# A change to a kernel

A Trainium2 kernel in Tile. Each change is traced through the code before it is run; then its result is given, and at the end why.

## The inputs

From the reference program:

~~~python
D_MODEL = 1024
BATCH = 1
SEQ = 1024
DEPTH = 1
PLE_DIM = 256
EXPAND = 2
D_MIX = EXPAND * D_MODEL
D_HGRN = D_MIX // 2
D_FOX = D_MIX - D_HGRN
HGRN_HEAD_DIM = 128
HGRN_HEADS = D_HGRN // HGRN_HEAD_DIM
FOX_HEAD_DIM = 64
FOX_HEADS = D_FOX // FOX_HEAD_DIM
HGRN_CHUNK = 32
FOX_BLOCK = 128
NORM_EPS = 1e-6
D_IN = 4 * D_HGRN + 4 * D_FOX + FOX_HEADS
SPLIT_POINTS = tuple(D_HGRN * j for j in range(1, 5)) + tuple(4 * D_HGRN + D_FOX * j for j in range(1, 5))
DEPTH_2 = 2
GRID_W = 64
CTX_LEN = 256
N_MIXERS = 2
HEAD_DIM = 64
N_HEADS = D_MODEL // HEAD_DIM
A_KV_HEADS = 4
A_GROUPS = N_HEADS // A_KV_HEADS
A_WINDOW = 128
A_BLOCK = 128
A_INNER = N_HEADS * HEAD_DIM
A_KV_DIM = A_KV_HEADS * HEAD_DIM
A_IN_DIM = 2 * A_INNER + 2 * A_KV_DIM
B_KH_MAX = 8
B_KW = 16
B_QW = 16
B_REG_W = 2 * B_KW
B_INNER = N_HEADS * HEAD_DIM
B_IN_DIM = 4 * B_INNER
ROPE_BASE = 10000.0
LN_EPS = 1e-5
NEG_INF = -1e30
DEEPNORM_ALPHA = (2.0 * DEPTH_2) ** 0.25
N_LAYERS_B = DEPTH_2 // 2
def setup_inputs(seed=0):
    out = dict(first_inputs(seed))
    for name, value in second_inputs(seed + 1).items():
        if name != "x":
            out[name + "_2"] = value
    return out
def setup_inputs(seed=0):
    import zlib
    import numpy as np
    out = dict(_drawn_inputs(seed))
    spreads = {}
    factors = {'b_ada_2': 8.0, 'a_sink_2': 45.56, 'b_rel_bias_2': 4.457, 'ctx_2': 2.828}
    for name, (base, spread) in spreads.items():
        noise = np.random.default_rng([zlib.crc32(name.encode()), seed]).standard_normal(out[name].shape)
        drawn = base * np.exp(spread * noise) if base else spread * noise
        out[name] = __import__('jax').numpy.asarray(drawn.astype(out[name].dtype))
    for name, factor in factors.items():
        out[name] = (out[name] * factor).astype(out[name].dtype)
    return out
~~~

## The kernel

This version passes the check below. Parts that the changes do not touch are left out, as marked.

~~~python
from contextlib import ExitStack
import numpy as np
import concourse.bass as bass
import concourse.tile as tile
from concourse import mybir
from concourse.masks import make_identity
F32 = mybir.dt.float32
F32R = mybir.dt.float32r
BF16 = mybir.dt.bfloat16
I32 = mybir.dt.int32
U32 = mybir.dt.uint32
AF = mybir.ActivationFunctionType
ALU = mybir.AluOpType
AX = mybir.AxisListType
PSUM = bass.MemoryType.PSUM
DRAM = bass.MemoryType.DRAM
P = 128
BIG = 3.0e38
ALPHA = float(4.0 ** 0.25)
# ... lines 20 to 26 stand in the diff
        self.cost, self.fn, self.w = cost, fn, w
def merge(main, fill, span=1.0):
    tm = max(1.0, sum(x.cost for x in main) * span)
    tf = sum(x.cost for x in fill)
    out, i, done, acc = [], 0, 0.0, 0.0
    for it in main:
        while i < len(fill) and done + 0.5 * fill[i].cost <= tf * min(1.0, acc / tm):
            out.append(fill[i])
            done += fill[i].cost
            i += 1
        out.append(it)
        acc += it.cost
    return out + fill[i:]
def mix(items, extra, first=2, step=3):
    out = list(items)
    for x, it in enumerate(extra):
        out.insert(min(first + x * (step + 1), len(out)), it)
    return out
# ... lines 45 to 50 left out
class Kern:
    def __init__(self, tc, ctx, a, out):
# ... lines 53 to 59 left out
        self.drops, self.later, self.late = [], [], 0
# ... lines 61 to 63 left out
        for n, sh in (("lf_d", [8, P, 1024]), ("kk_d", [8, P, 1024]), ("fsum", [16, 1024]), ("y_d", [16, P, 1024]),
# ... lines 65 to 68 left out
            setattr(self, n, self.dram.tile(sh, F32, name=n, tag=n))
    def run(self, items):
        ws = [it.w for it in items if isinstance(it.w, tuple)]
# ... lines 72 to 74 left out
        def load_to(k, must=False):
            nonlocal n_load
            while n_load <= min(k, len(ws) - 1):
                src, c0, ncol, k0, nk = ws[n_load][:5]
                ready = ws[n_load][6] if len(ws[n_load]) > 6 else None
# ... lines 80 to 83 left out
                self.nc.sync.dma_start(
                    out=raw, in_=src[k0 * P:(k0 + nk) * P, c0:c0 + ncol].rearrange("(k p) c -> p k c", p=P))
                W[n_load] = raw
                n_load += 1
        def hi_to(k):
            nonlocal n_hi
            while n_hi <= min(k, n_load - 1):
                if ws[n_hi][5] != "raw":
# ... lines 92 to 96 left out
        def split_to(k):
            nonlocal n_split
            hi_to(k)
            while n_split <= min(k, n_load - 1):
                if ws[n_split][5] != "raw":
# ... lines 102 to 107 left out
        def ahead():
            k = idx + 2 if idx + 2 < len(ws) and ws[idx + 1][5] == "raw" else idx + 1
            return idx if k < len(ws) and ws[k][5] == "late" else k
        for it in items:
# ... lines 112 to 129 left out
            if self.late:
                self.after(self.late, lambda k=ahead(): split_to(k))
# ... lines 132 to 139 left out
            n -= 1
    def after(self, n, fn):
        self.later.append([n, fn])
    def tick(self, it):
        flush = it.w == "flush"
        for x in self.later:
            x[0] -= it.cost > 100
        due = [x for x in self.later if flush or x[0] <= 0]
        self.later = [x for x in self.later if not (flush or x[0] <= 0)]
        for x in due:
            x[1]()
        if flush and self.later:
            self.tick(it)
    def lateness(self, n, pool=0):
        def fn():
            self.late, self.lo_pool = n, pool
        return Item(0, fn)
# ... lines 157 to 173 stand in the diff
        return y
    def split(self, x, hi, lo, eng="pool", lo_eng=None):
        self.split_hi(x, hi, eng)
        (lo_eng or self.nc.vector).tensor_tensor(out=lo, in0=x, in1=hi.bitcast(F32), op=ALU.subtract)
    def split_hi(self, x, hi, eng="pool"):
        if eng == "pool":
            self.nc.gpsimd.tensor_scalar(out=hi, in0=x, scalar1=1.0, scalar2=0.0, op0=ALU.mult, op1=ALU.add)
        else:
            self.nc.scalar.activation(out=hi, in_=x, func=AF.Copy)
    def evac_split(self, ps, hi, lo, scale):
        nc = self.nc
        nc.scalar.activation(out=hi, in_=ps, func=AF.Identity, scale=scale)
        nc.vector.scalar_tensor_tensor(out=lo, in0=ps, scalar=scale, in1=hi.bitcast(F32),
                                       op0=ALU.mult, op1=ALU.subtract)
    def mm3(self, ps, pairs, first=True, last=True):
        nc = self.nc
        n = len(pairs)
        for i, (ah, al, bh, bl) in enumerate(pairs):
            nc.tensor.matmul(out=ps, lhsT=ah, rhs=bh, start=(first and i == 0), stop=False)
            nc.tensor.matmul(out=ps, lhsT=ah, rhs=bl, start=False, stop=False)
# ... lines 194 to 202 left out
    def proj(self, src, c0, chunks, evac, tag="pz"):
        st = {}
        out = []
        for ci, (t0, n) in enumerate(chunks):
            for part in range(4):
                def fn(w=None, ci=ci, t0=t0, n=n, part=part):
# ... lines 209 to 212 left out
                    wh, wl = st["w"]
                    self.mm3(st["pz"], [(wh[:, k, :], wl[:, k, :]) + self.ucols(k, t0, n)
# ... lines 215 to 217 left out
                w = (src, c0, P, 0, 8, "split") if ci == 0 and part == 0 else None
                out.append(Item(6 * max(107, n * 0.422), fn, w))
        return out
    def stream(self, src, c0, nk, xT, toks, consume, alloc=None):
        st = {}
        out = []
        for k0 in range(0, nk, 2):
            for x, t in enumerate(toks):
                def fn(w=None, k0=k0, x=x, t=t):
# ... lines 227 to 230 left out
                    wh, wl = st["w"]
                    self.mm3(st[t], [xT(k0 + k, t) + (wh[:, k, :], wl[:, k, :]) for k in range(2)],
# ... lines 233 to 235 left out
                out.append(Item(6 * 217, fn, (src, c0, 512, k0, 2, "split") if x == 0 else None))
        return out
    def silu_gate(self, pz, sg):
        nc = self.nc
        nc.scalar.activation(out=sg, in_=pz, func=AF.Tanh, scale=0.5)
        nc.vector.scalar_tensor_tensor(out=sg, in0=sg, scalar=1.0, in1=pz, op0=ALU.add, op1=ALU.mult)
    def pools(self, *specs):
        st = ExitStack()
        return [st.enter_context(self.tc.tile_pool(name=n, bufs=b)) for n, b in specs], st.close
    def phase_f(self):
# ... lines 246 to 248 left out
        (sb, s1, sm), close = self.pools(("fs", 2), ("fc", 1), ("fm", 2))
# ... lines 250 to 255 left out
        def load_x(ts):
            for t in ts:
# ... lines 258 to 261 left out
        def norm(ts):
            ss = sm.tile([P, 4], F32, name="ss", tag="ss")
            for j, t in enumerate(ts):
                sq = s1.tile([P, 1024], BF16, name="sq", tag="sq", bufs=2)
                nc.scalar.activation(out=sq, in_=xs[t], func=AF.Square, accum_out=ss[:, j:j + 1])
            n = len(ts)
            r = self.rsqrt(sm, ss[:, 0:n], n, 1.0 / 1024, 1e-6, f"n{n}r")
            for j, t in enumerate(ts):
                x = xs[t]
                if j % 2 == 0:
                    nc.vector.tensor_scalar_mul(out=x, in0=x, scalar1=r[:, j:j + 1])
                else:
                    nc.scalar.activation(out=x, in_=x, func=AF.Copy, scale=r[:, j:j + 1])
# ... lines 275 to 280 left out
        def lower():
# ... lines 282 to 285 left out
            nc.vector.tensor_tensor(out=le, in0=le, in1=l1m, op=ALU.mult)
# ... lines 287 to 312 left out
        def f_fox():
# ... lines 314 to 317 left out
            def setup():
                nc.sync.dma_start(out=wz, in_=w_in[:, 8192:8208].rearrange("(k p) c -> p k c", p=P))
                nc.gpsimd.memset(zero, 0.0)
                for w_ in (wzh, wzl):
                    nc.gpsimd.tensor_scalar(out=w_, in0=zero.rearrange("p (k c) -> p k c", k=8), scalar1=1.0,
                                            scalar2=0.0, op0=ALU.mult, op1=ALU.add)
# ... lines 324 to 336 left out
            def post():
# ... lines 338 to 341 left out
                nc.vector.tensor_tensor_scan(out=ze, data0=zf, data1=zero[0:16, :], initial=0.0, op0=ALU.add,
                                             op1=ALU.add)
# ... lines 344 to 347 left out
        def values(c0, dst, th, ch):
            def consume(t, acc):
                vs = sb.tile([P, 512], F32, name="vs", tag="vs")
                nc.scalar.activation(out=vs, in_=acc, func=AF.Copy)
                nc.sync.dma_start(out=dst[t * P:(t + 1) * P, ch * 512:(ch + 1) * 512], in_=vs)
            return self.stream(w_in, c0 + ch * 512, 8, lambda k, t: self.ucols(k, t * P, P),
# ... lines 354 to 368 left out
        vals = [values(c0, dst, th, ch) for c0, dst in ((2048, self.vh_d), (6144, self.vx_d))
                for th in range(2) for ch in range(2)]
        fox_setup, fox, fox_post = f_fox()
        items = [Item(0, start), Item(0, lambda: norm((0, 1))), Item(0, None, "next"),
                 Item(0, lambda: norm((2, 3))), Item(0, lambda: load_x((4, 5, 6, 7)))]
        items += [Item(436, lambda k=k: transp(0, k)) for k in range(8)]
        items += vals[0][:2] + [Item(0, lambda: norm((4, 5, 6, 7))), Item(0, load_small)]
# ... lines 376 to 395 left out
    def phase_h(self):
# ... lines 397 to 399 left out
        def start():
# ... lines 401 to 414 left out
            for i in range(2):
                at.append(s1.tile([P, 4, P], F32, name="at", tag=f"at{i}"))
                kl.append({64: s1.tile([P, 4, 64], F32, name="kl64", tag=f"kl64_{i}")})
                for h in (32, 16, 8, 4, 2):
                    kl[i][h] = s1.tile([P, 512], F32, name=f"kl{h}", tag=f"kl{h}_{i}")
            d.update(sb=sb, gnh=gnh, msk=msk, mdi=mdi, rs=rs, at=at, kl=kl, qq={}, sg={}, V={}, g={})
# ... lines 421 to 424 left out
        def load_v(h):
            d["V"][h] = d["sb"].tile([P, 8, P], F32, name="V", tag="V")
            nc.sync.dma_start(out=d["V"][h], in_=self.vh_d[:, h * P:(h + 1) * P].rearrange("(t p) c -> p t c", p=P))
        def q_evac(h):
            def evac(pz, t0, n):
                t = d["sb"].tile([P, 4, 192], F32, name="qq", tag=f"qq{t0}")
                nc.scalar.activation(out=t[:, :, 64:192], in_=pz.rearrange("p (c t) -> p c t", c=4),
                                     func=AF.Copy, scale=float(P) ** -0.5)
# ... lines 433 to 436 left out
                t = d["sb"].tile([P, 512], F32, name="sg", tag=f"sg{t0}")
# ... lines 438 to 480 left out
        items = [Item(0, start), Item(0, lambda: load_v(0)), Item(0, groups[0]["load"])]
# ... lines 482 to 484 left out
        items += [Item(0, lambda: clear(1)), self.lateness(K['lh'])]
        for h in range(8):
# ... lines 487 to 494 left out
            items += merge(main[h], fill, K['sh'] if h < 7 else K['sh7'])
# ... lines 496 to 498 left out
    def hgrn_group(self, d, g):
# ... lines 500 to 509 left out
        def prep_st():
# ... lines 511 to 513 left out
            for c in (P, 32):
                nc.vector.tensor_tensor_scan(out=s[f"b{c}"], data0=d["rs"][c], data1=s["lf"], initial=0.0,
                                             op0=ALU.mult, op1=ALU.add)
# ... lines 517 to 520 left out
            nc.gpsimd.tensor_tensor(out=ke, in0=ke, in1=c4(s["kk"]), op=ALU.mult)
        def prep_level(lv):
# ... lines 523 to 526 left out
            sh = [P, 4, 64 // lv, lv]
            e = sb.tile([P, 512], F32, name="e", tag="e", bufs=3)
            ev = e.rearrange("p (c b two h) -> p c b two h", c=4, two=2, h=lv)
            r = b[:, :, :, 0, lv - 1:lv].to_broadcast(sh)
# ... lines 531 to 539 left out
            eng.tensor_tensor(out=ko, in0=ev[:, :, :, 0, :], in1=kv[:, :, :, 0, :], op=ALU.mult)
            ql = s[f"ql{lv}"] = sb.tile([P, 4, 64], F32, name="ql", tag="ql", bufs=5)
            qv = qq[:, :, 64:192].rearrange("p c (b two h) -> p c b two h", two=2, h=lv)
            nc.gpsimd.tensor_tensor(out=ql.rearrange("p c (b h) -> p c b h", h=lv), in0=ev[:, :, :, 1, :],
                                    in1=qv[:, :, :, 1, :], op=ALU.mult)
        def prep_l1():
# ... lines 546 to 550 left out
            nc.gpsimd.tensor_tensor(
                out=qq[:, :, 0:64], in0=e,
                in1=qq[:, :, 64:192].rearrange("p c (b two) -> p c b two", two=2)[:, :, :, 1], op=ALU.mult)
        def prep_q0():
# ... lines 555 to 558 left out
            nc.gpsimd.tensor_tensor(out=q0, in0=q0, in1=d["qq"][g][:, :, 64:192], op=ALU.mult)
# ... lines 560 to 567 left out
        def st2():
            V = d["V"][h]
            ds = self.bank("tr", [P, 4, P])
            for c in range(4):
                nc.tensor.matmul(out=ds[:, c, :], lhsT=s["kts"][:, c, :], rhs=V[:, hf * 4 + c, :], start=True,
                                 stop=True)
            Ss = d["sb"].tile([P, 4, P], F32, name="Ss", tag="Ss")
            prev = d["g"][g - 1]["states"][4] if hf else None
            s["states"] = [prev]
            for c in range(4):
                if prev is None:
                    nc.vector.tensor_copy(out=Ss[:, c, :], in_=ds[:, c, :])
                else:
                    nc.vector.scalar_tensor_tensor(out=Ss[:, c, :], in0=prev, scalar=s["ebl"][:, c, :],
                                                   in1=ds[:, c, :], op0=ALU.mult, op1=ALU.add)
                prev = Ss[:, c, :]
                s["states"].append(prev)
# ... lines 585 to 602 left out
        def level1():
            at = d["at"][g % 2]
            k4, qq = c4(s["kk"]), d["qq"][g]
            for c2 in range(2):
# ... lines 607 to 610 left out
                a2 = at[:, c2 * 2:c2 * 2 + 2, :]
                nc.vector.copy_predicated(
                    out=a2, mask=d["mdi"].rearrange("p (o t) -> p o t", o=1).to_broadcast([P, 2, P]),
                    data=sc[:, :, 64:192])
                nc.vector.copy_predicated(
                    out=a2.rearrange("p c (b two) -> p c b two", two=2)[:, :, :, 1],
                    mask=d["msk"][:, 5, :].rearrange("p (o t) -> p o t", o=1).to_broadcast([P, 2, 64]),
                    data=sc[:, :, 0:64])
        def out():
            sb, V = d["sb"], d["V"][h]
            at = d["at"][g % 2]
            o = self.bank("ov", [P, 4, P])
            for c in range(4):
                st = s["states"][c]
                nc.tensor.matmul(out=o[:, c, :], lhsT=at[:, c, :], rhs=V[:, hf * 4 + c, :], start=True,
                                 stop=(st is None))
                if st is not None:
                    nc.tensor.matmul(out=o[:, c, :], lhsT=s["q0"][:, c, :], rhs=st, start=False, stop=True)
            ss = sb.tile([P, 4], F32, name="ss", tag="ss")
            sq = sb.tile([P, 4, P], BF16, name="sq", tag="sq", bufs=1)
            for c in range(4):
                nc.scalar.activation(out=sq[:, c, :], in_=o[:, c, :], func=AF.Square, accum_out=ss[:, c:c + 1])
            r = self.rsqrt(sb, ss, 4, 1.0 / P, 1e-6, "hr", True)
            on = s["on"] = sb.tile([P, 4, P], F32, name="on", tag="on", bufs=1)
            def scale():
                for c in range(4):
                    nc.scalar.activation(out=on[:, c, :], in_=o[:, c, :], func=AF.Copy, scale=r[:, c:c + 1])
            self.drops.append(scale)
        def out_t():
            ot = self.bank("tr", [P, 4, P])
            for c in range(4):
                nc.tensor.transpose(ot[:, c, :], s["on"][:, c, :], self.ident)
            y = d["sb"].tile([P, 512], F32, name="y", tag="y")
            nc.vector.scalar_tensor_tensor(out=y, in0=ot.rearrange("p c t -> p (c t)"), scalar=d["gnh"][:, h:h + 1],
                                           in1=d["sg"][g], op0=ALU.mult, op1=ALU.mult)
# ... lines 646 to 653 left out
    def stages(self, high, low, done, lag):
        def first():
            high(0)
            self.after(1, lambda: (high(1), low(0)))
            self.after(2, lambda: (low(1), done()))
        if lag:
            self.after(lag, first)
        else:
            first()
# ... lines 663 to 687 left out
    def split_q(self, src, qs, done, views=((lambda t: t, lambda t: t),), lag=0):
# ... lines 689 to 693 left out
        def low(e):
            for vs, vd in views:
                nc.vector.scalar_tensor_tensor(out=vd(qs[e][rows[1 - e]]), in0=vs(src[rows[e]]), scalar=0.125,
                                               in1=vd(qs[e][rows[e]]).bitcast(F32), op0=ALU.mult, op1=ALU.subtract)
# ... lines 698 to 701 left out
    def soft(self, sb, L, parts, init, extra=0):
# ... lines 703 to 705 left out
        for i, (S, b, w) in enumerate(parts):
            nc.vector.tensor_tensor_reduce(out=L[:, n:n + w], in0=S, in1=b, scale=-1.0, scalar=init,
                                           op0=ALU.add, op1=ALU.min, accum_out=m[:, i:i + 1])
# ... lines 709 to 717 left out
    def attend(self, units, finish, seg):
# ... lines 719 to 721 left out
        segs = [[] for _ in range(n // seg)]
# ... lines 723 to 769 left out
    def phase_x(self):
# ... lines 771 to 782 left out
        def load(j):
            sb = d["sb"]
            d["V"][j] = sb.tile([P, 8, P], F32, name="V", tag="V")
# ... lines 786 to 800 left out
                q = [d["sb"].tile([P, 512], F32R, name=f"q{i}", tag=f"q{i}", bufs=3) for i in range(2)]
# ... lines 802 to 805 left out
                t = d["sb"].tile([P, 512], F32, name="sg", tag="sg", bufs=3)
# ... lines 807 to 825 left out
                L = d["sb"].tile([P, 1024], F32, name="L", tag="L", bufs=ATT_LAG)
                return L, self.soft(d["sb"], L, parts, BIG)
            def out():
                if qq == 3:
                    d["ov"] = self.bank("ov", [P, 4, P])
                return d["ov"][:, qq, :]
# ... lines 832 to 844 left out
        items = [Item(0, None, "next"), Item(0, start), Item(0, lambda: load(0))]
# ... lines 846 to 887 left out
        self.mod = [cp.tile([P, 24, 2], F32, name=f"mod{l}", tag=f"mod{l}") for l in range(2)]
# ... lines 889 to 905 left out
    def ada_items(self, l, c):
        nc, a, cp = self.nc, self.a, self.const
        st = {}
        def mul(w):
# ... lines 910 to 915 left out
            st["mc"] = cp.tile([P, P], F32, name="mc", tag="mc")
            nc.scalar.activation(out=st["mc"], in_=pm, func=AF.Copy)
        def post():
            mc = st["mc"]
            pt = self.bank("pz", [P, P])
            nc.tensor.transpose(pt, mc, self.ident)
            m = self.mod[l][:, c, :]
            nc.vector.tensor_reduce(out=m, in_=pt.rearrange("p (g r) -> p r g", g=4)[:, 0:2, :], axis=AX.X,
                                    op=ALU.add)
            nc.vector.tensor_scalar(out=m, in0=m, scalar1=self.ba[l][:, c:c + 1],
                                    scalar2=(1.0 if 8 <= c < 16 else 0.0), op0=ALU.add, op1=ALU.add)
        def gates():
            pt = self.bank("pz", [P, P])
            nc.tensor.transpose(pt[0:16, :], self.mod[l][:, 16:24, :].rearrange("p k r -> p (k r)"), self.ident)
            gt = cp.tile([P, P], F32, name="gt", tag="mc")[0:16]
# ... lines 931 to 957 left out
    def phase_o(self):
        nc, a = self.nc, self.a
        d = {}
        def start():
            (vp,), self.close_va = self.pools(("av", 1),)
            self.rot = [vp.tile([P, 1024], F32, name=n, tag=n) for n in ("cos", "sin")]
            self.VA = vp.tile([P, 10, 256], F32, name="V", tag="V")
            (sb, s1), d["close"] = self.pools(("os", 2), ("o1", 1))
# ... lines 966 to 975 left out
            pr = d["sb"].tile([P, 4, 256], F32, name="pr", tag="pr", bufs=1)
# ... lines 977 to 985 left out
        def w_out(th, ch):
# ... lines 987 to 989 left out
            def consume(t, acc):
                h = d["h1"][th][t][:, ch * 512:(ch + 1) * 512]
                nc.vector.tensor_tensor(out=h, in0=h, in1=acc, op=ALU.add)
            it = self.stream(a["w_out"][0], ch * 512, 16,
                             lambda k, t: tuple(self.Y[th][p][k // 4][:, k % 4, t * P:(t + 1) * P] for p in range(2)),
                             range(4), consume)
            for t in range(4 if ch == 0 else 0):
# ... lines 997 to 1005 left out
        def gate(th, ch):
            gs = {}
            def consume(t, acc):
                g = gs[t] = d["sb"].tile([P, 512], F32, name="g", tag="g", bufs=4)
                nc.scalar.activation(out=g, in_=acc, func=AF.Tanh, scale=0.5)
            it = self.stream(a["w_ple_gate"][0], ch * 512, 8,
                             lambda k, t: tuple(d["H"][p][:, k, t * P:(t + 1) * P] for p in range(2)),
                             range(4), consume)
            def ple(w):
                wh, wl = w
                for t in range(4):
                    pl = self.bank("pz", [P, 512])
                    self.mm3(pl, [tuple(d["pt"][p][:, k, t * P:(t + 1) * P] for p in range(2))
                                  + (wh[:, k, :], wl[:, k, :]) for k in range(2)])
                    h, g = d["h1"][th][t], gs.pop(t)
                    hs = h[:, ch * 512:(ch + 1) * 512]
                    nc.vector.scalar_tensor_tensor(out=g, in0=g, scalar=1.0, in1=pl, op0=ALU.add, op1=ALU.mult)
                    nc.vector.scalar_tensor_tensor(out=hs, in0=g, scalar=0.5, in1=hs, op0=ALU.mult, op1=ALU.add)
            return it, Item(5200, ple, (a["w_ple"][0], ch * 512, 512, 0, 2, "split"))
        def norm(th):
            st = {}
            def square(t):
                sb = d["sb"]
                if t == 0:
                    st["ss"] = sb.tile([P, 4], F32, name="ss", tag="ss")
                sq = sb.tile([P, 1024], BF16, name="sq", tag="sq", bufs=1)
                nc.scalar.activation(out=sq, in_=d["h1"][th][t], func=AF.Square, accum_out=st["ss"][:, t:t + 1])
            def root(x):
                if x == 0:
                    st["r"] = self.rsqrt(d["sb"], st["ss"], 4, 1.0 / 1024, 1e-6, "or", True)
                self.drip(2 if x < 5 else 99)
            def scale(t):
                h = d["h1"][th][t]
                nc.vector.scalar_tensor_tensor(out=h, in0=h, scalar=st["r"][:, t:t + 1], in1=d["fn"], op0=ALU.mult,
                                               op1=ALU.mult)
                r0 = th * 512 + t * P
                nc.sync.dma_start(out=self.h_d[r0:r0 + P, :], in_=h)
            return [Item(1, lambda t=t: square(t)) for t in range(4)] + [Item(1, lambda x=x: root(x))
                                                                        for x in range(6)] + [
                Item(1, lambda t=t: scale(t)) for t in range(4)]
# ... lines 1046 to 1051 left out
        s10, p10 = gate(1, 0)
        s11, p11 = gate(1, 1)
        s00, p00 = gate(0, 0)
        s01, p01 = gate(0, 1)
        items = [Item(0, start), Item(0, lambda: load_p(1))]
# ... lines 1057 to 1066 left out
        items += spread(merge(s00, norm(1)), (9, 1, [Item(0, load_rot)])) + merge(s01[:4] + [p00] + s01[4:], mod(1), 0.9) + [p01]
        return items, norm(0), mod(0), [Item(0, lambda: d["close"](), "flush")]
    def phase_a(self, norm, mod1, close_o, y_load):
# ... lines 1070 to 1072 left out
        def start():
            (uc,), d["close_u"] = self.pools(("auc", 1),)
            self.UC = self.ctx_u(uc)
            (s1, sb), d["close"] = self.pools(("a1", 1), ("as", 2))
# ... lines 1077 to 1095 left out
        def values(toks):
            st = {}
            def fn(x, half, w=None):
# ... lines 1099 to 1103 left out
                acc = st[x - y]
                wh, wl = st["w"]
                self.mm3(acc[:, y * 256:(y + 1) * 256],
                         [self.ucols(4 * half + k, t * P, P) + (wh[:, k, :], wl[:, k, :]) for k in range(4)],
                         half == 0 and y == 0, half == 1 and y == 1)
                if half and y:
                    nc.scalar.activation(out=self.VA[:, t - 1:t + 1, :],
                                         in_=acc.rearrange("p (t c) -> p t c", t=2), func=AF.Copy)
# ... lines 1112 to 1114 left out
        def rope(pz, t0):
# ... lines 1116 to 1118 left out
            nc.vector.tensor_tensor(out=t1, in0=pz, in1=d["cos"][:, t0:t0 + 512], op=ALU.mult)
            nc.vector.stream_shuffle(out=t2, in_=pz, mask=[(i + 16) % 32 for i in range(32)])
            nc.gpsimd.tensor_tensor(out=t2, in0=t2, in1=d["sin"][:, t0:t0 + 512], op=ALU.mult)
            nc.gpsimd.tensor_tensor(out=t1, in0=t1, in1=t2, op=ALU.add)
# ... lines 1123 to 1127 left out
                    kk[kp] = [d["sb"].tile([P, 2, 1280], F32R, name=f"k{e}", tag=f"k{e}", bufs=1 + e)
                              for e in range(2)]
# ... lines 1130 to 1135 left out
                q = [d["sb"].tile([P, 512], F32R, name=f"q{e}", tag=f"q{e}", bufs=4) for e in range(2)]
# ... lines 1137 to 1142 left out
                t = d["sb"].tile([P, n], F32, name="sg", tag="sg", bufs=3)
# ... lines 1144 to 1146 left out
        def unit(i, qb, e):
# ... lines 1148 to 1152 left out
            def score():
# ... lines 1154 to 1156 left out
                if nw:
                    S = self.bank("S", [P, nw])
                    c0 = win[0] * P
                    self.scores(S, st, [x[:, c0:c0 + nw] for x in k])
# ... lines 1161 to 1165 left out
                L = d["sb"].tile([P, 641], F32, name="L", tag="L", bufs=ATT_LAG)
                nc.vector.tensor_copy(out=L[:, nw + 256:nw + 257], in_=d["sk"][:, hd:hd + 1])
                return L, self.soft(d["sb"], L, parts, d["sk"][:, hd:hd + 1], 1)
            def out():
                qq = qb % 4
                if qq == 0:
                    d["ov"] = self.bank("ov", [P, 4, P])
                return d["ov"][:, qq, :]
            return {"score": score, "nk": len(kbs), "width": 5, "out": out, "cost": 120 * len(kbs),
                    "vs": lambda x: self.VA[:, kbs[x], kv * 64:kv * 64 + 64]}
        def finish(i, t0, n):
            def fn():
                y = d["sg"][i, t0]
                nc.vector.scalar_tensor_tensor(out=y, in0=d["ov"][:, 0:n // P, :].rearrange("p c t -> p (c t)"),
                                               scalar=0.5, in1=d["sg"][i, t0], op0=ALU.mult, op1=ALU.mult)
                nc.sync.dma_start(out=self.y2_d[i, :, t0:t0 + n], in_=y)
                if i == 7:
                    self.y_done.add(("a", t0))
# ... lines 1184 to 1187 left out
        items = merge(vals, norm, 0.8) + [Item(0, None, "next")] + merge(k0[:3], mod1) + close_o + [Item(0, start)]
        cm = ctx_mod(0) + ctx_mod(1)
        items += spread(k0[3:] + q0, (K['c0'], K['cs'], cm[:4]), (K['c1'], K['cs'], cm[4:])) + values((0, 1, 2, 3, 8, 9))
# ... lines 1191 to 1193 left out
        items.append(self.lateness(K['la'], K['pa']))
        items.append(Item(0, lambda: d.update(lag=K['ra'])))
# ... lines 1196 to 1200 left out
        for i, main in enumerate(self.attend(units, fin, 20)):
# ... lines 1202 to 1206 left out
            ada = [x for c in range(sum(K['na'][:i]), sum(K['na'][:i + 1])) for x in self.ada_items(1, c)]
            fill = mix(fill, ada, 3, K['ae'] if i < 7 else K['e7'])
            if i < 7:
                items += merge(main, fill, K['sa'])
            else:
                last = merge(main, fill, K['a1'])
                items += spread(last, (len(last) * K['a2'] // 100, K['a3'], y_load))
# ... lines 1214 to 1216 left out
    def ln_half(self, sb, h, acc, ch, gate):
        nc = self.nc
        sl = slice(ch * 512, (ch + 1) * 512)
        tm = sb.tile([P, 512], F32, name="tm", tag="tm")
        nc.vector.tensor_tensor(out=tm, in0=acc, in1=gate[:, sl], op=ALU.mult)
        nc.vector.scalar_tensor_tensor(out=h[:, sl], in0=h[:, sl], scalar=ALPHA, in1=tm, op0=ALU.mult, op1=ALU.add)
    def ln_norm(self, env, store):
        nc = self.nc
        st = {}
        def stats(t):
            sb, hs = env()[:2]
            n = len(hs)
            if t == 0:
                st["mv"] = sb.tile([P, n, 2], F32, name="mv", tag=f"mv{n}")
            bs = sb.tile([P, 2, 6], F32, name="bs", tag="bs")
            for i in range(2):
                nc.vector.bn_stats(out=bs[:, i, :], in_=hs[t][:, i * 512:(i + 1) * 512])
            nc.vector.bn_aggr(out=st["mv"][:, t, :], in_=bs)
        def root(x):
            sb, hs = env()[:2]
            n = len(hs)
            mv = st["mv"]
            if x == 0:
                st["r"] = r = self.rsqrt(sb, mv[:, :, 1], n, 1.0, 1e-5, f"lr{n}", True)
                st["nm"] = nm = sb.tile([P, n], F32, name="nm", tag=f"nm{n}")
                self.drops.append(lambda: nc.vector.scalar_tensor_tensor(out=nm, in0=mv[:, :, 0], scalar=-1.0, in1=r,
                                                                         op0=ALU.mult, op1=ALU.mult))
            self.drip(2 if x < 5 else 99)
        def apply(t):
            sb, hs, lg, lb = env()
            h = hs[t]
            nc.scalar.activation(out=h, in_=h, func=AF.Identity, scale=st["r"][:, t:t + 1],
                                 bias=st["nm"][:, t:t + 1])
            nc.vector.tensor_tensor(out=h, in0=h, in1=lg, op=ALU.mult)
            (nc.vector if t % 2 else nc.gpsimd).tensor_tensor(out=h, in0=h, in1=lb, op=ALU.add)
            store(t, h)
        return lambda n: [Item(1, lambda t=t: stats(t)) for t in range(n)] + [
            Item(1, lambda x=x: root(x)) for x in range(6)] + [Item(1, lambda t=t: apply(t)) for t in range(n)]
    def ln_params(self, s1, l):
        nc, a = self.nc, self.a
        lg, lb = (s1.tile([P, 1024], F32, name=n, tag=n) for n in ("lg", "lb"))
        nc.sync.dma_start(out=lg, in_=a["ln_g_2"][l:l + 1, :].to_broadcast([P, 1024]))
        nc.sync.dma_start(out=lb, in_=a["ln_b_2"][l:l + 1, :].to_broadcast([P, 1024]))
        return lg, lb
    def phase_ln0(self):
# ... lines 1262 to 1270 left out
        G = ([(t * P, self.h_d, t * P, 0) for t in range(4)],
# ... lines 1272 to 1292 left out
        def load_h(g, t):
            _, res, r0, _ = G[g][t]
            nc.sync.dma_start(out=d["h"][g][t], in_=res[r0:r0 + P, :])
        def out(g, ch):
            def consume(t, acc):
                self.ln_half(d["sb"], d["h"][g][t], acc, ch, d["gt"][G[g][t][3]])
            def cols(k, t):
                c, x = divmod(G[g][t][0], 512)
                return tuple(d["y"][c][p][k][:, x:x + P] for p in range(2))
            return self.stream(a["a_w_out_2"][0], ch * 512, 8, cols, range(len(G[g])), consume)
        def norm(g):
            def store(t, h):
                if G[g][t][3] == 0:
                    r0 = G[g][t][2]
                    nc.sync.dma_start(out=self.h2_d[r0:r0 + P, :], in_=h)
            return self.ln_norm(lambda: (d["sb"], d["h"][g], d["lg"], d["lb"]), store)(len(G[g]))
# ... lines 1309 to 1315 left out
        def params():
            d["lg"], d["lb"] = self.ln_params(d["s1"], 0)
        h_items = lambda g: [Item(1, lambda t=t: load_h(g, t)) for t in range(len(G[g]))]
        y1 = load_y(1)
        items = [Item(0, start)] + spread(out(0, 0), (2, 2, [Item(1, lambda: load_g(0))] + h_items(0)), (9, 4, y1[:2]))
        items += spread(out(0, 1), (1, 4, y1[2:]), (9, 4, load_y(2)), (6, 4, [Item(1, params)]))
        items += spread(out(1, 0), (1, 1, norm(0) + [Item(1, new_u)]), (2, 2, h_items(1) + [Item(1, lambda: load_g(1))]))
        items += spread(out(1, 1), (K['m0'], 2, mod(0, 0)))
        m1, mc = mod(1, 0), mod(1, 1)
        return (load_y(0), items, norm(1), [Item(0, new_uc)] + m1 + mc,
                [Item(0, lambda: d["close"](), "flush")], [Item(0, lambda: d["close_u"]())])
    def phase_b(self, norm1, mod1, close_l, close_u, wload):
# ... lines 1328 to 1331 left out
        d = {"q": {}, "k": {}, "sg": {}, "V": {}, "bt": {}, "mk": {}}
        def start():
            (s1, sb), d["close"] = self.pools(("b1", 1), ("bs", 2))
# ... lines 1335 to 1337 left out
            d["mc"] = s1.tile([P, 3, 32], F32, name="mc", tag="mc")
            nc.sync.dma_start(out=d["mc"], in_=a["c_nbc"])
# ... lines 1340 to 1342 left out
        def values(toks, ch):
            def consume(t, acc):
                vs = self.lsb.tile([P, 512], F32, name="vs", tag="tm")
                nc.scalar.activation(out=vs, in_=acc, func=AF.Copy)
                nc.sync.dma_start(out=self.v_d[t * P:(t + 1) * P, ch * 512:(ch + 1) * 512], in_=vs)
            return self.stream(w_in, 2048 + ch * 512, 8, lambda k, t: self.ucols(k, t * P, P), toks, consume)
        def load_v(i):
            src = self.v_d[0:1024, i * P:(i + 1) * P].rearrange("(r c) d -> r c d", c=64)
            def load(x):
                if x == 0:
                    d["V"][i] = d["sb"].tile([P, 18, P], F32, name="V", tag="V")
                V = d["V"][i]
                if x == 16:
                    nc.sync.dma_start(out=V[:, 16:18, :], in_=self.v_d[1024:1280, i * P:(i + 1) * P]
                                      .rearrange("(t p) c -> p t c", p=P))
                else:
                    rc, c = divmod(x, 4)
                    nc.sync.dma_start(out=V[:, x, :], in_=src[4 * rc:4 * rc + 4, CS[c]:CS[c] + 32, :])
# ... lines 1361 to 1363 left out
                q = [d["sb"].tile([P, 4, P], F32R, name=f"q{e}", tag=f"q{e}", bufs=3) for e in range(2)]
# ... lines 1365 to 1371 left out
                    kk[i] = [d["sb"].tile([P, 1280], F32R, name=f"k{e}", tag=f"k{e}") for e in range(3)]
# ... lines 1373 to 1377 left out
                t = d["sb"].tile([P, 512], F32, name="sg", tag="sg", bufs=2)
# ... lines 1379 to 1381 left out
        def bias(i, rg, e, ct):
            b = d["sb"].tile([P, 384], F32, name="bt", tag=f"bt{e}", bufs=3)
# ... lines 1384 to 1388 left out
            def mask():
# ... lines 1390 to 1392 left out
                nc.gpsimd.tensor_tensor(
                    out=bv, in0=bv, op=ALU.add,
                    in1=d["mr"][:, rg, :].rearrange("p (r o) -> p r o", o=1).to_broadcast([P, 12, 32]))
                nc.gpsimd.tensor_tensor(
                    out=bv, in0=bv, op=ALU.add,
                    in1=d["mc"][:, ct, :].rearrange("p (o c) -> p o c", o=1).to_broadcast([P, 12, 32]))
# ... lines 1399 to 1401 left out
        def unit(i, rg, cb, e):
# ... lines 1403 to 1418 left out
                L = d["sb"].tile([P, 640], F32, name="L", tag="L", bufs=ATT_LAG)
                return L, self.soft(d["sb"], L, ((S1, d["bt"][i, rg, e, ct], 384), (S2, d["zr"], 256)), BIG)
            def out():
                if cb == 0:
                    d["ov"] = self.bank("ov", [P, 4, P])
                return d["ov"][:, cb, :]
            vt = [(rg + x) * 4 + cb for x in range(3)] + [16, 17]
            return {"score": score, "nk": 5, "width": 5, "out": out, "cost": 600,
                    "vs": lambda x: d["V"][i][:, vt[x], 64 * e:64 * e + 64]}
        def finish(i, rg):
            def fn():
                y = sg = d["sg"][i, rg]
                for q in range(8):
                    nc.vector.scalar_tensor_tensor(
                        out=y[:, q * 64:(q + 1) * 64].rearrange("p (b c) -> p b c", b=4),
                        in0=d["ov"][:, :, (7 - q) * 16:(8 - q) * 16], scalar=0.5,
                        in1=sg[:, q * 64:(q + 1) * 64].rearrange("p (b c) -> p b c", b=4), op0=ALU.mult,
                        op1=ALU.mult)
                nc.sync.dma_start(out=self.y3_d[i, :, rg * 512:(rg + 1) * 512], in_=y)
                if i == 7:
                    self.y_done.add(("b", rg))
            return fn
        half = CHUNKS[:2]
        items = spread(values(range(0, 4), 0) + values(range(0, 4), 1), (K['n1'], 1, norm1), (K['m1'], 1, mod1[:9]),
                       (K['mc'], 1, mod1[9:]))
# ... lines 1444 to 1453 left out
        items.append(self.lateness(K['lb'], K['pb']))
        for i, main in enumerate(self.attend(units, fin, 16)):
# ... lines 1456 to 1461 left out
            if i < 7:
                items += merge(main, fill, K['sb'])
            else:
                n = len(main) * K['b1'] // 100
                wl = [Item(1, x.fn, x.w) for x in wload]
                items += merge(main[:n], fill) + spread(main[n:], (0, K['ws'], wl[:4] + [self.lateness(0)] + wl[4:5]), (len(main) * K['b2'] // 100 - n, K['yy'], wl[5:]))
        return items + [self.lateness(0), Item(0, lambda: d["close"](), "flush")] + close_u
    def phase_ln1(self):
        nc, a = self.nc, self.a
        wsrc = a["b_w_out_2"][0]
        d = {"y": {}, "h": {}, "done": False}
        def start():
            (sb, s1), d["close"] = self.pools(("ls1", 2), ("l11", 1))
            d.update(sb=sb, s1=s1)
        def params():
            d["lg"], d["lb"] = self.ln_params(d["s1"], 1)
        def gate():
            d["gt"] = d["s1"].tile([P, 1024], F32, name="gt", tag="gt")
            nc.sync.dma_start(out=d["gt"], in_=self.gate_d[2:3, :].to_broadcast([P, 1024]))
        def new_w():
            d["W"] = self.new_u((P, 4, 512))
        def keep(raw, ch, k0):
            q, s = ch * 2 + k0 // 4, k0 % 4
            d["done"] = ch and k0 == 6
            self.split(raw, d["W"][0][q][:, s:s + 2, :], d["W"][1][q][:, s:s + 2, :], K['we'], nc.gpsimd if K['wl'] >> (ch * 4 + k0 // 2) & 1 else None)
        y3 = self.y3_d.rearrange("k p t -> (k p) t")
        def load_h(t):
# ... lines 1489 to 1509 stand in the diff
                wload.append(Item(0, lambda raw, ch=ch, k0=k0: keep(raw, ch, k0), (wsrc, ch * 512, 512, k0, 2, "raw")))
        def ready(t):
            return ("b", t // 4) in self.y_done and (t < 2 or d["done"])
        def keep_y(t, y):
# ... lines 1514 to 1535 stand in the diff
            items = self.phase_f() + self.phase_h() + self.phase_x()
            o, norm_o, mod_o, close_o = self.phase_o()
            y_a, ln, norm1, mod1, close_l, close_u = self.phase_ln0()
            items += o + self.phase_a(norm_o, mod_o, close_o, y_a)
            wload, ln1 = self.phase_ln1()
            items += ln + self.phase_b(norm1, mod1, close_l, close_u, wload) + ln1
            self.run(items)
def consts():
    import ml_dtypes
    f32 = np.float32
    c = {}
    lev = np.zeros((P, 6, 64), np.uint32)
    s = np.arange(P)[:, None]
    j = np.arange(64)[None, :]
    for i, h in enumerate((32, 16, 8, 4, 2, 1)):
        b = j // h
        lev[:, i] = (s >= b * 2 * h) & (s < b * 2 * h + h)
# ... lines 1553 to 1568 left out
    mc = np.zeros((P, 3, 32), f32)
    for rr in range(8):
        for qc in range(16):
# ... lines 1572 to 1575 left out
            for ct, (c0, cs) in enumerate(((0, 0), (16, 8), (48, 32))):
                cq = min(max(c0 + qc - 8, 0), 48)
                kc = cs + np.arange(32)
                mc[rr * 16 + qc, ct] = np.where((kc >= cq) & (kc < cq + 16), 0, -1e30)
    c["c_nbr"] = mr
    c["c_nbc"] = mc
# ... lines 1582 to 1598 left out
~~~

## The check

Each version is built for the chip and then run in the instruction-level simulator with its race detector on. The run must end, and the outputs must be finite and agree with the reference within bounds. A version can fail by a data race, a semaphore race, a deadlock, NaN or inf, wrong values, a read of memory that it has not written, or a refusal by the build. The simulator fills memory that was never written with NaN and refuses most reads of bytes that still belong to an earlier tile. Tile gives a tile its slot at its first write; tiles of one tag take their slots in the order in which the code first writes them, while other ready work may be reordered; a deadlock over slots is found when the kernel is built.

## Change 1, to the kernel above

~~~diff
--- before.py
+++ after.py
@@ -20,7 +20,7 @@
 CHUNKS = ((0, 512), (512, 512), (1024, 256))
 RAW_BUFS = 3
 ATT_LAG = 3
-K = dict(ws=5,yy=4,we='pool',wl=15,b1=35,b2=90,c0=3,c1=7,cs=1, pa=1,px=1,pb=1,e7=3, a1=0.9,a2=75,a3=4,ae=4, na=(3,)*8, n1=1, m1=20, mc=26, ah=1, m0=2, la=2, lx=0, lb=0, lh=2, ra=9, sh=0.93, sh7=0.6, sx=0.95, sa=0.95, sb=0.95)
+K = dict(po=1,fc=5200,ws=5,yy=4,we='pool',wl=15,b1=35,b2=90,c0=3,c1=7,cs=1, pa=1,px=1,pb=1,e7=3, a1=0.9,a2=75,a3=4,ae=4, na=(3,)*8, n1=1, m1=20, mc=26, ah=1, m0=2, la=2, lx=0, lb=0, lh=2, ra=9, sh=0.93, sh7=0.6, sx=0.95, sa=0.95, sb=0.95)
 class Item:
     __slots__ = ("cost", "fn", "w")
     def __init__(self, cost, fn, w=None):
@@ -157,17 +157,9 @@
     def rsqrt(self, pool, x, n, mean, eps, tag, later=False):
         nc = self.nc
         m, y, w = (pool.tile([P, n], F32, name=tag + c, tag=tag + c) for c in "myw")
-        i1 = pool.tile([P, n], I32, name=tag + "i", tag=tag + "i")
         V = nc.vector
         ops = [lambda: V.tensor_scalar(out=m, in0=x, scalar1=mean, scalar2=eps, op0=ALU.mult, op1=ALU.add),
-               lambda: V.tensor_scalar(out=i1, in0=m.bitcast(I32), scalar1=1, scalar2=None,
-                                       op0=ALU.logical_shift_right),
-               lambda: V.tensor_scalar(out=y.bitcast(I32), in0=i1, scalar1=-1.0, scalar2=float(0x5F3759DF),
-                                       op0=ALU.mult, op1=ALU.add)]
-        for _ in range(3):
-            ops += [lambda: V.tensor_tensor(out=w, in0=y, in1=y, op=ALU.mult),
-                    lambda: V.scalar_tensor_tensor(out=w, in0=w, scalar=-0.5, in1=m, op0=ALU.mult, op1=ALU.mult),
-                    lambda: V.scalar_tensor_tensor(out=y, in0=w, scalar=1.5, in1=y, op0=ALU.add, op1=ALU.mult)]
+               lambda: nc.gpsimd.tensor_scalar(out=y, in0=m, scalar1=-0.5, scalar2=None, op0=ALU.pow)]
         self.drops += ops
         if not later:
             self.drip()
@@ -1489,21 +1481,23 @@
             d["h"][t] = d["sb"].tile([P, 1024], F32, name="h", tag="h", bufs=5)
             nc.sync.dma_start(out=d["h"][t], in_=self.h2_d[t * P:(t + 1) * P, :])
         def store(t, h):
-            nc.sync.dma_start(out=self.out[0, t * P:(t + 1) * P, :], in_=h)
+            nc.scalar.dma_start(out=self.out[0, t * P:(t + 1) * P, :], in_=h)
         def out(t, ch):
             yh, yl = d["y"][t]
             W, h = d["W"], d["h"].get(t)
             acc = self.bank("S" if ch else "pz", [P, 512])
             self.mm3(acc, [(yh[:, k, :], yl[:, k, :], W[0][ch * 2 + k // 4][:, k % 4, :],
                             W[1][ch * 2 + k // 4][:, k % 4, :]) for k in range(8)])
-            if t < 2 and ch == 0:
-                return acc
+            if ch == 0:
+                d["acc", t] = acc
+                return
             self.ln_half(d["sb"], h, acc, ch, d["gt"])
         def first(t, y):
             d["y"][t] = y
             out(t, 0)
-        def norm(t):
-            return self.ln_norm(lambda: (d["sb"], [d["h"][t]], d["lg"], d["lb"]), lambda _, h: store(t, h))(1)
+        def norm(*ts):
+            return self.ln_norm(lambda: (d["sb"], [d["h"][t] for t in ts], d["lg"], d["lb"]),
+                                lambda x, h: store(ts[x], h))(len(ts))
         wload = [Item(0, new_w)]
         for ch in range(2):
             for k0 in range(0, 8, 2):
@@ -1514,22 +1508,19 @@
             d["y"][t] = y
         yw = lambda t: (y3, t * P, P, 0, 8, "late" if t == 0 else "split", lambda: ready(t))
         wload[5:5] = [Item(0, lambda y, t=t: keep_y(t, y), yw(t)) for t in range(2)]
-        def early(t):
-            acc = out(t, 0)
-            d["acc", t] = acc
         def late(t):
             self.ln_half(d["sb"], d["h"][t], d.pop(("acc", t)), 0, d["gt"])
-        o0 = [Item(5200, lambda t=t: early(t)) if t < 2 else Item(5200, lambda y, t=t: first(t, y), yw(t))
+        o0 = [Item(5200, lambda t=t: out(t, 0)) if t < 2 else Item(K['fc'], lambda y, t=t: first(t, y), yw(t))
               for t in range(8)]
         o1 = [Item(5200, lambda t=t: out(t, 1)) for t in range(8)]
         lh = [Item(0, lambda t=t: load_h(t)) for t in range(8)]
-        items = [Item(0, start), o0[0]] + lh[:2] + [Item(0, gate)] + wload[7:9] + [Item(0, lambda: late(0))] + wload[9:]
-        items += [o0[1], Item(0, params), Item(0, lambda: late(1)), o1[0]] + lh[2:4] + norm(0) + [o1[1]]
-        prev = norm(1)
+        ll = [Item(0, lambda t=t: late(t)) for t in range(8)]
+        items = [Item(0, start), o0[0]] + lh[:2] + [Item(0, gate)] + wload[7:9] + [ll[0]] + wload[9:]
+        items += [o0[1], Item(0, params), ll[1], o1[0]] + lh[2:4] + [o1[1]]
         for t in range(2, 8):
-            items += lh[t + 2:t + 3] + [o0[t]] + prev + [o1[t]]
-            prev = norm(t)
-        items += prev
+            prev = norm(6) if t == 7 else [] if t % 2 else norm(t - 2, t - 1)
+            items += lh[t + 2:t + 3] + [o0[t]] + prev + [ll[t], o1[t]]
+        items += norm(7)
         return wload[:7], items + [Item(0, lambda: d["close"](), "flush")]
     def build(self):
         with self.tc.manual_schedule():
~~~

### Trace

1. The hunks, in order.
- `K`: gains `po=1` and `fc=5200`.
- `rsqrt`: the `i1` tile, the shift, the seed and three Newton rounds go. One `nc.gpsimd.tensor_scalar(out=y, in0=m, scalar1=-0.5, scalar2=None, op0=ALU.pow)` replaces them. Tile `w` stays declared. The list shrinks from 12 operations to 2. All callers are touched.
- `store` in `phase_ln1`: the output DMA moves from the sync queue to the scalar queue.
- `out`: for `ch == 0` and every t, the `pz` accumulator is parked in `d["acc", t]`.
- `norm(*ts)`: takes one or two row tiles, bringing tags `mv2`, `lr2m/y/w`, `nm2`.
- Item list: `early` goes, `ll[t]` runs `late(t)` for all t, norms run as pairs. Tags `h` (bufs=5), `pz`, `S`, `tm`.

2. Constants. `K['fc']` is 5200, the cost `o0` had before. No printed line reads `po`.

3. Memory of the new GpSimd operands. The Trainium skill, GPSIMD Engine Reference, states that this engine has no PSUM access. `m` and `y` come from `pool.tile([P, n], F32)`, and the callers pass `sm`, `sb` or `d["sb"]`, made by `self.pools`, which calls `tile_pool(name=n, bufs=b)` with the SBUF default. The caller's `x` is read only by the vector operation. Both operands are fp32 SBUF over 128 partitions, so this closes.

4. The operation itself. Does GpSimd take `ALU.pow` in `tensor_scalar`? The printed GpSimd `tensor_scalar` calls use only `op0=ALU.mult, op1=ALU.add` with two immediates. The form `scalar2=None` with no `op1` appeared in the removed shift, but on the vector engine. Which ALU operations a GpSimd `tensor_scalar` may carry, the Trainium skill does not say. The skill's ScalarE: Activation LUTs page gives the route for an inverse root as a VectorE reciprocal followed by a `Sqrt` activation, and names no power operation. The kernel itself spent twelve vector operations on this root, and no printed line uses `pow` on any engine. The question stays open, and it is met at build time, at the first call in `norm((0, 1))` of `phase_f`, on a [128, 2] tile.

5. Values, should the operation be accepted. `m = x*mean + eps`, where x is a sum of squares or a `bn_aggr` variance, so m is at least about 1e-6 or 1e-5 and the power −0.5 is at most about 1000. Finite, and equal to what three Newton rounds approximated.

6. Ordering around the new instruction. The vector engine writes `m`, GpSimd reads it and writes `y`, then vector and scalar operations read `r`. No semaphore is written by hand; all are tracked tiles. The removed block held only vector-to-vector dependencies. Its GpSimd neighbours (`split_hi`, the `lb` add) touch other tiles, and each element stays in its partition.

7. Tile `w` is now never written or read. It gets a slot only at a first write, so it takes none. How the builder treats a tile with no accessor is not printed.

8. Emission order of `drops`. In `root`, x=0 appends `m`, `y`, `nm`, and `drip(2)` emits `m`, `y`; x=1 emits `nm`, before any `apply`. In `phase_o`, `root(0)` emits both before `scale`. In `hgrn_group.out` the list is `m`, `y`, `scale`, down from 13 entries. The drip calls of that phase are left out; a shorter list empties after no more calls than before, so `on` is written no later relative to `out_t`.

9. `store`. A plain fp32 copy from SBUF to DRAM; the skill's DMA: Bandwidth & Descriptors page lists ACT as an HWDGE issuer for plain transfers. `apply(x)` passes the local index and `store(ts[x], h)` maps it back: `norm(2, 3)` writes rows 256–383 and 384–511. The stores cover (0,1), (2,3), (4,5), 6, 7, each once. The store waits on the vector or GpSimd add written before it, so the scalar queue waits only backwards in the code.

10. Which norms run where. t=2: `norm(0, 1)`; t=3: `[]`; t=4: `norm(2, 3)`; t=5: `[]`; t=6: `norm(4, 5)`; t=7: `norm(6)`; then `norm(7)`. Each needs `ll` and `o1` of its tiles earlier. `ll[1]`, `o1[0]`, `o1[1]` precede trip 2; `o1[3]` ends trip 3; `o1[5]` ends trip 5; `o1[6]` ends trip 6. `params` precedes all of them. Every `h` has both halves updated before `stats`.

11. Slots of `h`, bufs=5. Before the loop h0 to h3 are loaded: four slots.
- t=2: `lh[4]` takes the fifth; `norm(0, 1)` then frees h0, h1.
- t=3: `lh[5]` takes a freed slot; live 2,3,4,5.
- t=4: `lh[6]` makes five; `norm(2, 3)` frees two.
- t=5: `lh[7]` makes four.
- t=6, 7: `lh[8:9]` and `lh[9:10]` are empty.
The peak is five, and each release comes from work written before the load that needs it. No cycle.

12. The parked accumulator. `o0[t]` calls `first`, which calls `out(t, 0)` and sets `d["acc", t]`; `ll[t]` pops it in the same trip. Between them stands only `prev`, whose printed `stats`, `root`, `apply` use no bank. One `pz` tile is live at a time, as `ll[0]` precedes `o0[1]` and `ll[1]` precedes `o0[2]`. `o1[t]` takes `S`. `mm3` begins with `start=True`. `late` reads `d["h"][t]`, loaded two trips earlier. The body of `bank` is left out.

13. The `y` tiles. `o0[t]` and `o1[t]` still sit in one trip, so the split operands live over the same span of weight items. The norm items cost 1 and `ll` costs 0, so neither counts in `x[0] -= it.cost > 100`.

14. Small tags. `mv2` is [128, 2, 2]; `mv[:, :, 1]` is [128, 2], matching `m`. `stats` allocates at t==0 and fills both rows before `root`. `bs` has two slots, each released by its `bn_aggr`. Three uses of each `*2` tag rotate over two slots, each finished a trip pair earlier. Growth is a few hundred bytes per partition against the removed `i` tag.

15. Weighing. Steps 8 to 14 close: slots peak at `bufs=5`, indices map correctly, the accumulator is read within its trip. The one new instruction form is `ALU.pow` on GpSimd, supported by nothing printed, and it is the first changed line the build meets. A refusal there would occur on every schedule and ahead of anything at run time; the unused `w` is a smaller build risk. If the operation is accepted, steps 5 and 6 indicate a pass. The forecast is a refusal by the build, with a pass as the main alternative.

Verdict before the run: the build refuses it (chance of passing: 42 in 100).

### Result

The version was refused by the build.

~~~text
AssertionError: tensor_scalar on nc.gpsimd: op0=pow and op1=bypass must each be one of bypass, add, subtract, mult, max, min, is_equal, is_gt, is_ge, is_le, is_lt, the Pool engine's TENSOR_SCALAR op set (neuron-cc: NCC_IXCG966 "Instruction engine check failed (Pool)"; a bit-vector op pair is a Vector-engine-only form there, NCC_IBIR766). not_equal and the bit-vector ops run on nc.vector.tensor_scalar; divide, pow, mod and abs_max on neither engine's tensor_scalar
  line 260, in norm: r = self.rsqrt(sm, ss[:, 0:n], n, 1.0 / 1024, 1e-6, f"n{n}r")
  line 165, in rsqrt: self.drip()
  line 139, in drip: self.drops.pop(0)()
  line 162, in <lambda>: lambda: nc.gpsimd.tensor_scalar(out=y, in0=m, scalar1=-0.5, scalar2=None, op0=ALU.pow)]
~~~

## Trying a fix

Step 4 left this question open and step 15 forecast it: the message names `op0=pow` with `op1=bypass` on `nc.gpsimd`, reached from `norm` line 260 through `drip` to the lambda on line 162. It excludes `pow` from both engines' `tensor_scalar`; the repair here goes back to another root, the earlier Newton rounds.

~~~diff
--- before.py
+++ after.py
@@ -160,5 +160,12 @@
         V = nc.vector
         ops = [lambda: V.tensor_scalar(out=m, in0=x, scalar1=mean, scalar2=eps, op0=ALU.mult, op1=ALU.add),
-               lambda: nc.gpsimd.tensor_scalar(out=y, in0=m, scalar1=-0.5, scalar2=None, op0=ALU.pow)]
+               lambda: V.tensor_scalar(out=w.bitcast(I32), in0=m.bitcast(I32), scalar1=1, scalar2=None,
+                                       op0=ALU.logical_shift_right),
+               lambda: V.tensor_scalar(out=y.bitcast(I32), in0=w.bitcast(I32), scalar1=-1.0,
+                                       scalar2=float(0x5F3759DF), op0=ALU.mult, op1=ALU.add)]
+        for _ in range(3):
+            ops += [lambda: V.tensor_tensor(out=w, in0=y, in1=y, op=ALU.mult),
+                    lambda: V.scalar_tensor_tensor(out=w, in0=w, scalar=-0.5, in1=m, op0=ALU.mult, op1=ALU.mult),
+                    lambda: V.scalar_tensor_tensor(out=y, in0=w, scalar=1.5, in1=y, op0=ALU.add, op1=ALU.mult)]
         self.drops += ops
         if not later:
~~~

The root again consists of forms that built before, and `w` also holds the shifted integer, so the `i1` tile stays removed. The list has 12 operations, 13 with `nm`; five calls of `drip(2)` and one of `drip(99)` empty it before any `apply`. The paired norms, parked accumulators and scalar-queue stores stay. A slot cycle in left-out lines or the space of the new `lr2`, `mv2` and `nm2` tags is the remaining risk. Chance of passing: 85 in 100.

The patched version passed the check.

The run confirms that the build accepts the restored root and that this version, which was not run on a chip, passes the check. The patch cures the fault. It gives up the two-operation list and the move of the root to GpSimd, but keeps the removal of `i1` and the changes in `phase_ln1`. No other printed line uses `pow`.

## Why change 1 failed

The deciding rule comes from the build's message: both operations of a GpSimd `tensor_scalar` have to be in the Pool engine's set, and the vector engine's form does not offer a power either, so a change of engine alone would not help. Before the change the root used a shift, multiplies and adds on `nc.vector`, and the printed GpSimd calls in `split_hi` and `setup` used `ALU.mult` with `ALU.add`.

On a chip. The build refuses this version, so no program exists and nothing reaches a chip.

The trace in hindsight. Step 4 decided it: it found `ALU.pow` on GpSimd supported by no printed line and placed the failure at build time in `norm` of `phase_f`. It left legality open, so step 15 forecast the refusal on a guess, which the message settles. One clause of step 15 is false as worded: `K` and the changed item lists of `phase_ln1` are evaluated before `self.run(items)`, so the `pow` call is not "the first changed line the build meets". Step 12's "loaded two trips earlier" holds only for t from 4 to 7: `lh[:2]` and `lh[2:4]` load `h` for t from 0 to 3 before the loop. Each load still precedes its `late(t)`, so the step's conclusion is unchanged.

Step 7's doubt about an unused `w` was not tested, since the patched version writes `w`. Steps 8 and 12 rested on left-out lines, the `phase_h` drip calls and the body of `bank`. Step 8's counts for the new list apply to two operations; the patched version has the earlier twelve again.

To carry over. When a change puts a new `ALU` operation into a `tensor_scalar`, check it against that engine's operation set first: by the build's message, GpSimd takes only bypass, add, subtract, mult, max, min and five comparisons, and `divide`, `pow`, `mod` and `abs_max` run on neither GpSimd's nor the vector engine's form.
